# A change to a kernel

A Trainium2 kernel in raw Bass. Each change is traced through the code before it is run; then its result is given, and at the end why.

## The inputs

From the reference program:

~~~python
D_MODEL = 1024
BATCH = 1
SEQ = 512
DEPTH = 1
CHUNK = 64
MAX_STREAM_CHUNKS = 64
POOL_WINDOWS = (2, 4, 8, 16)
POOL_GROUPS = len(POOL_WINDOWS)
D_POOL = D_MODEL // 2
POOL_GW = D_POOL // POOL_GROUPS
D_CONV = D_MODEL // 2
CONV_WIDTH = 31
N_HEADS = 8
QK_NOPE = 64
QK_ROPE = 32
V_HEAD = 64
Q_LORA = 384
KV_LORA = 256
ROPE_THETA = 10000.0
Q_BLOCK = 128
N_BRANCH = 3
OFF_CONV = D_POOL
OFF_Q = OFF_CONV + 2 * D_CONV
OFF_KV = OFF_Q + Q_LORA
OFF_KR = OFF_KV + KV_LORA
OFF_GATE = OFF_KR + QK_ROPE
D_IN = OFF_GATE + N_BRANCH * D_MODEL
IN_SPLITS = (OFF_CONV, OFF_Q, OFF_KV, OFF_KR, OFF_GATE)
N_EXPERTS = 16
N_GROUPS = 4
EXPERTS_PER_GROUP = N_EXPERTS // N_GROUPS
TOPK_GROUPS = 1
TOP_K = 2
D_EXPERT = 512
MOE_BLOCK = 128
D_PLE = 256
DEEPNORM_ALPHA = (2 * DEPTH) ** 0.25
DEEPNORM_BETA = (8 * DEPTH) ** -0.25
LN_EPS = 1e-5
RMS_EPS = 1e-6
DEPTH_2 = 2
N_EVEN = (DEPTH_2 + 1) // 2
N_ODD = DEPTH_2 // 2
ALPHA = (2 * DEPTH_2) ** 0.25
BETA = (8 * DEPTH_2) ** -0.25
def setup_inputs(seed=0):
    out = dict(first_inputs(seed))
    for name, value in second_inputs(seed + 1).items():
        if name != "x":
            out[name + "_2"] = value
    return out
def setup_inputs(seed=0):
    import zlib
    import numpy as np
    out = dict(_drawn_inputs(seed))
    spreads = {}
    factors = {'conv_ln_b': 3.173,
     'q_norm_g': 5.097,
     'kv_norm_g': 4.255,
     'ssm_conv_b_2': 8.0,
     'ssm_d_2': 3.714,
     'ssm_norm_g_2': 8.0,
     'ffn_conv_b_2': 8.0}
    for name, (base, spread) in spreads.items():
        noise = np.random.default_rng([zlib.crc32(name.encode()), seed]).standard_normal(out[name].shape)
        drawn = base * np.exp(spread * noise) if base else spread * noise
        out[name] = jnp.asarray(drawn.astype(out[name].dtype))
    for name, factor in factors.items():
        out[name] = (out[name] * factor).astype(out[name].dtype)
    return out
~~~

## The kernel

This version passes the check below. Parts that the changes do not touch are left out, as marked.

~~~python
from contextlib import ExitStack
import numpy as np
import concourse.bass as bass
from concourse import mybir
F32 = mybir.dt.float32
I32 = mybir.dt.int32
ALU = mybir.AluOpType
ACT = mybir.ActivationFunctionType
AX = mybir.AxisListType
P = 128
S = 512
D = 1024
C8 = D // P
NT = S // P
# ... lines 15 to 31 left out
NEG = -1e30
TWO_PI = 2.0 * np.pi
MAGIC = 1.5 * 2.0 ** 23
STAGES = [("in", 19, 5), ("uq", 3, 8), ("uk", 1, 4), ("uv", 1, 0), ("att", 0, 4 * HEADS1),
          ("branch", 24, 0), ("wout", 12, 12), ("pg", 6, 6), ("ple", 4, 16),
# ... lines 37 to 43 stand in the diff
def starts(rows, k):
    out, at = {}, 0
    for row in rows:
        out[row[0]] = at
        at += row[k]
    return out, at
SLAB0, NSLABS = starts(STAGES, 1)
# ... lines 51 to 56 stand in the diff
       ("ssm_norm_g", 8), ("ffn_conv0", 132), ("ffn_conv1", 132), ("ffn_b0", 44), ("ffn_b1", 44),
       ("lnm0_g", 8), ("lnm0_b", 8), ("lnm1_g", 8), ("lnm1_b", 8), ("lnf0_g", 8), ("lnf0_b", 8),
       ("lnf1_g", 8), ("lnf1_b", 8), ("dt_bias", 1), ("a_log", 1), ("b_f", 1), ("router_bias", 16),
       ("router", 128), ("w_dt", 128), ("w_f", 128), ("pool_w", 512)]
PAR0, NPAR = starts(PAR, 1)
CST = [("mean_d", 128), ("ln_eps", 1), ("rms_eps", 1), ("zero", 1), ("one", 1),
       ("ident", 128), ("ones", 128), ("mean_p", 128), ("mask_fox", 128), ("mask_mla", 128), ("mask_ssd", 128), ("invcnt", 64),
# ... lines 64 to 66 left out
NFIRST = CST0["ident"]
# ... lines 68 to 71 left out
MOE = dict(XG=0, XST=2048, YO=4096, SGB=6144, ACTB=6656, ACTT=7168, PG=7680, XTK=11776, SEL=15872, MT=17920,
           YG=22016, PLE=31712)
# ... lines 74 to 78 left out
class Count:
    def __init__(self, sem):
        self.sem, self.n, self.i, self.per = sem, 0, None, 0
    def inc(self, ins):
        ins.then_inc(self.sem, 1)
        self.n += 1
    def now(self, back=0):
        return self.n - back if self.i is None else self.i * self.per + (self.n - self.first * self.per - back)
    def enter(self, i, per, first=0):
        self.i, self.per, self.base, self.first = i, per, self.n, first
# ... lines 89 to 95 left out
def build(nc, w_stream, x, p, positions, par, cst, sel16, x_tok, y_slots, out):
    with ExitStack() as ctx:
        def sb(name, cols, dt=F32):
            return ctx.enter_context(nc.sbuf_tensor(name, [P, cols], dt))
        def sem(name):
            return ctx.enter_context(nc.semaphore(name))
        ring = sb("ring", NS * SLAB * P)
        Xt, Rt, SQt = sb("X", C8 * S), sb("R", C8 * S), sb("SQ", C8 * S)
        X, R, SQ = (t[:, :].rearrange("p (c s) -> p c s", s=S) for t in (Xt, Rt, SQt))
# ... lines 105 to 109 left out
        bank = [ctx.enter_context(nc.psum_tensor(f"bank{i}", [P, S], F32)) for i in range(8)]
        slab_full = [sem(f"slab_full{i}") for i in range(NS)]
        slab_used = sem("slab_used")
        e_full, e_used = [sem(f"e_full{i}") for i in range(ES)], sem("e_used")
        e_mfull, e_afull, x_index, pool_waited = (
            sem(n) for n in ("e_mfull", "e_afull", "x_index", "pool_waited"))
        e_mout, e_aout = [sem(f"e_mout{i}") for i in range(4)], [sem(f"e_aout{i}") for i in range(4)]
        m_full, a_full = sem("m_full"), sem("a_full")
        m_out = [sem(f"m_out{i}") for i in range(4)]
        a_out = [sem(f"a_out{i}") for i in range(4)]
        constants_loaded, first_loaded, warm = sem("constants_loaded"), sem("first_loaded"), sem("warm")
        x_loaded = [sem(f"x_loaded{n}") for n in range(len(X_PARTS))]
        loaded, p_loaded, sel_loaded = sem("loaded"), sem("p_loaded"), sem("sel_loaded")
        dve_step, act_step = sem("dve_step"), sem("act_step")
        ln_centred, ln_rstd, ln_scaled = sem("ln_centred"), sem("ln_rstd"), sem("ln_scaled")
        ln_squared, ln_done = sem("ln_squared"), sem("ln_done")
        r_centred, r_squared, r_sums, r_mean2, r_var, r_std, r_scaled, x_done = (
            sem(n) for n in ("r_centred", "r_squared", "r_sums", "r_mean2", "r_var", "r_std", "r_scaled", "x_done"))
        conv_in, pads_zero, pool_mixed, rope_q, k_rope, k_rope_in = (
            sem("conv_in"), sem("pads_zero"), sem("pool_mixed"), sem("rope_q"), sem("k_rope"), sem("k_rope_in"))
        att_q, att_v, att_masked, att_max, att_rs, att_prob = (
            sem(n) for n in ("att_q", "att_v", "att_masked", "att_max", "att_rs", "att_prob"))
        merged = sem("merged")
        b_full = [sem(f"b_full{n}") for n in range(2)]
        b_prod, b_copy, b_sum, b_out, b_weights, b_inputs = (
            sem(n) for n in ("b_prod", "b_copy", "b_sum", "b_out", "b_weights", "b_inputs"))
        routed, xtok_sent, slots_known, experts_known, slots_split, table_known = (
            sem(n) for n in ("routed", "xtok_sent", "slots_known", "experts_known", "slots_split", "table_known"))
        tok_sum, y_filled, gate_done, r_early, in_gate = (
            sem(n) for n in ("tok_sum", "y_filled", "gate_done", "r_early", "in_gate"))
        half_summed, half_centred, half_squared, half_squares, half_scaled, half_done = (
            sem(n) for n in ("half_summed", "half_centred", "half_squared", "half_squares", "half_scaled", "half_done"))
        xg_loaded, yo_sent = [sem(f"xg_loaded{n}") for n in range(2)], [sem(f"yo_sent{n}") for n in range(2)]
        yg_loaded = [sem(f"yg_loaded{n}") for n in range(2 * NT)]
        sc_in, sc_y, xbc_conv, xbc_done, dt_e, dt_ln, a_neg, dt_ready = (
            sem(n) for n in ("sc_in", "sc_y", "xbc_conv", "xbc_done", "dt_e", "dt_ln", "a_neg", "dt_ready"))
        ssd_dx, ssd_prev, ssd_l, ssd_e, ssd_m, ssd_d, ssd_u, dte = (
            sem(n) for n in ("ssd_dx", "ssd_prev", "ssd_l", "ssd_e", "ssd_m", "ssd_d", "ssd_u", "dte"))
        ffn_conv, ffn_g, ffn_silu = sem("ffn_conv"), sem("ffn_g"), sem("ffn_silu")
        st_prod, st_copy, st_sum, st_out, st_weights, st_inputs = (
            sem(n) for n in ("st_prod", "st_copy", "st_sum", "st_out", "st_weights", "st_inputs"))
        f_e, f_ln, f_cum, f_rows, f_ones, acs_twice = (
            sem(n) for n in ("f_e", "f_ln", "f_cum", "f_rows", "f_ones", "acs_twice"))
        out_done = sem("out_done")
        def pc(name, j=0, rows=slice(0, P)):
            return part[rows, PAR0[name] + j:PAR0[name] + j + 1]
        def column(i, per, base):
            return part[:, base:base + 1] if i is None else part[:, bass.ds(i * per + base, 1)]
        def pmat(name, k, w):
            return part[:, PAR0[name] + k * w:PAR0[name] + (k + 1) * w]
        def cm(name, w=P, rows=slice(0, P)):
            return cstt[rows, CST0[name]:CST0[name] + w]
        def ar(at, n, w=S, rows=slice(0, P)):
            return arena[rows, at:at + n * w].rearrange("p (c s) -> p c s", s=w)
        ident, ones, mean_p, mean_d = cm("ident"), cm("ones"), cm("mean_p"), cm("mean_d")
# ... lines 165 to 174 left out
        SGB, ACTB, ACTT = (arena[:, _o[n]:_o[n] + S] for n in ("SGB", "ACTB", "ACTT"))
        PG, XTK, YG, MT = ar(_o["PG"], 8), ar(_o["XTK"], 4, D), ar(_o["YG"], 2 * NT, D), ar(_o["MT"], 4, D)
# ... lines 177 to 200 left out
        def down_tile(b, last=False):
            return 4 * b + (2 if last else 4)
# ... lines 203 to 208 left out
        def down_slab(b, last=False):
            return 12 * b + (8 if last else 16)
# ... lines 211 to 215 left out
        ZS, XBC, BT, CBS = ar(_s["ZS"], 8), ar(_s["XBC"], 12), ar(_s["BT"], 2), ar(_s["CB"], 2)
# ... lines 217 to 219 left out
        DT, DTE, ACS, TK = (arena[:, _s[n]:_s[n] + S] for n in ("DTV", "DTE", "ACS", "TK"))
# ... lines 221 to 225 left out
        H = S // 2
# ... lines 227 to 256 left out
        STAGE_SLABS = {"in": (SLAB0["in"] + 5, 2), "gates": (SLAB0["branch"], 2), **{n: (SLAB0[n], 2) for n in ("s_in", "up0", "down0", "fqk", "up1", "down1")}}
# ... lines 258 to 309 left out
        RNORM = {name: dict(index=n, first=T0[stage] + {"sout": 4, "down0": -4, "down1": -4}.get(stage, 0), alpha=alpha)
                 for n, (name, stage, alpha) in enumerate((
                     ("ln1", "wout", ALPHA1), ("lnm0", "sout", ALPHA2), ("lnf0", "down0", ALPHA2),
                     ("lnm1", "fout", ALPHA2), ("lnf1", "down1", ALPHA2)))}
        DOWN_OF = {"lnf0": "down0", "lnf1": "down1"}
        HALF = (slice(0, H), slice(H, S))
# ... lines 316 to 318 left out
        def r_tile(name, m, h):
            return RNORM[name]["first"] + (m if m < 4 else m + 4 * h)
        def r_square(name, m, h):
            return 12 * RNORM[name]["index"] + (m if m < 4 else m + 4 * h) + 1
        def done(name, h, k):
            if name in RNORM:
                return x_done, 16 * RNORM[name]["index"] + 8 * h + k + 1
            return half_done, 16 * LN[name]["index"] + 8 * h + k + 1
# ... lines 327 to 332 left out
            return T0["ple"] + (m if m < 4 else 4 + 6 * h + PLE_HALF[h].index((0, m)))
        def pairs(v, j, h):
            return v[:, 2 * j:2 * j + 2, HALF[h]]
        def twice(v):
            return v.rearrange("p (o s) -> p o s", o=1).to_broadcast([P, 2, H])
# ... lines 338 to 343 stand in the diff
        def m_ready(eng, t, i=None, per=0):
            eng.wait_ge(m_full, lin(i, per, t + 1))
        def a_ready(eng, t, i=None, per=0):
            eng.wait_ge(a_full, lin(i, per, t + 1))
        def m_read(eng, t, i=None, per=0):
            eng.wait_ge(m_out[t % 4], lin(i, per // 4, t // 4 + 1))
        def a_read(eng, t, i=None, per=0):
            eng.wait_ge(a_out[t % 4], lin(i, per // 4, t // 4 + 1))
# ... lines 352 to 363 left out
        def abank(t):
            return bank[4 + t % 4]
        @block.sync
        def _(sp):
            for n, (h, k0, k1) in enumerate(X_PARTS):
                sp.dma_start(X[:, k0:k1, HALF[h]], x[k0 * P:k1 * P, HALF[h]].rearrange("(c p) s -> p c s", p=P))\
# ... lines 370 to 381 left out
            def run(first, last, back):
                rounds = (last - first) // NS
                with sp.Fori(0, rounds) as i:
                    for slab in range(first, first + NS):
                        load(slab, i * NS + (slab - back), i, NS)
                for slab in range(first + rounds * NS, last):
# ... lines 388 to 394 left out
            sp.wait_ge(a_full, A0["att"] + 4 * HEADS1)
            for r in range(12):
                if r - 2 in BPLAIN:
                    sp.wait_ge(a_full, proj_tile(2 * (r - 2) + 1) + 1)
# ... lines 399 to 431 left out
            for h in range(2):
                for k in range(C8):
                    sp.wait_ge(*done("lnf1", h, k))
                    sp.dma_start(out[k * P:(k + 1) * P, HALF[h]], X[:, k, HALF[h]]).then_inc(out_done, 16)
            sp.wait_ge(out_done, 2 * 16 * C8)
        @block.tensor
        def _(pe):
# ... lines 439 to 476 left out
            def stats(name, waits=(), between=None):
# ... lines 478 to 481 left out
                if n["ln"]:
# ... lines 483 to 487 left out
                    mm.then_inc(a_full, 1)
# ... lines 489 to 497 left out
                mm.then_inc(a_full, 1)
            def provisional_mean(name):
# ... lines 500 to 505 left out
                pe.matmul(abank(t)[:, :], mean_p, R[:, 0], start=True, stop=True).then_inc(a_full, 1)
            def half_mean(name, h):
# ... lines 508 to 520 left out
                mm.then_inc(a_full, 1)
            def half_mean_square(name, h):
# ... lines 523 to 531 left out
                mm.then_inc(a_full, 1)
            def r_stats(name, h):
# ... lines 534 to 540 left out
                pe.matmul(abank(t)[:, 0:H], mean_d, R[:, 7, HALF[h]], start=False, stop=True).then_inc(a_full, 1)
                pe.wait_ge(r_squared, r_square(name, 7, h))
                pe.matmul(abank(t + 1)[:, 0:H], mean_d, square_of(7)[:, HALF[h]], start=False, stop=True)\
                    .then_inc(a_full, 1)
# ... lines 545 to 563 left out
            def four_by_halves(t0, name, between):
                n0 = st["n"]
                for h in range(2):
                    for j in range(4):
# ... lines 568 to 572 left out
                        for k in range(C8):
                            if j == 0:
                                pe.wait_ge(*done(name, h, k))
# ... lines 576 to 585 left out
            def attention(name, first, second, third=None, fourth=None):
# ... lines 587 to 597 left out
                def transposes(h, i=None):
                    pe.wait_ge(att_prob, lin(i, 8, 4 * (a["h0"] + h + 1)))
                    for n, blocks in enumerate((((0, 0), (1, 0), (2, 0), (3, 0)), ((1, 1), (2, 1), (3, 1)),
# ... lines 601 to 603 left out
                        for m, (q, k) in enumerate(blocks):
                            tr = pe.transpose(abank(t)[:, m * P:(m + 1) * P],
                                              a["PR"][:, 4 * (h % 2) + q, k * P:(k + 1) * P], ident)
                        tr.then_inc(a_full, 1)
                def values(h, i=None):
# ... lines 609 to 612 left out
                    for n, blocks in enumerate((((0, 0, 0), (1, 1, 512)),
# ... lines 614 to 620 left out
                        mm.then_inc(a_full, 1)
# ... lines 622 to 645 left out
            def products_of(stage, norm, between=None):
# ... lines 647 to 665 left out
                def eight_products():
                    for h in range(2):
                        for n in range(4):
# ... lines 669 to 674 left out
                            for k in range(C8):
                                if n == 0:
                                    pe.wait_ge(*done(norm, h, k))
# ... lines 678 to 697 left out
                def product(p, out, w, v, start, used=0, normed=False, between=None):
                    for n, k in enumerate(chunk_pairs(p)):
                        if normed:
                            pe.wait_ge(*done(norm, 0, 2 * k))
# ... lines 702 to 790 left out
            def latent_values():
                for t in range(NT):
                    a_read(pe, A0["uv"] + t - 4)
                for k in range(2):
                    w = weights(4)
                    for t in range(NT):
                        mm = pe.matmul(abank(A0["uv"] + t)[:, :], CKV[:, k, t * P:(t + 1) * P], w,
                                       start=(k == 0), stop=(k == 1))
                        signal(mm, a_full if k == 1 else None)
            def pool_mixes():
                for g in range(4):
# ... lines 802 to 804 left out
                    pe.matmul(abank(t)[:, :], pmat("pool_w", g, P), UP[:, g, 16:16 + S], start=True, stop=True)\
                        .then_inc(a_full, 1)
# ... lines 807 to 809 left out
            def projection(n):
# ... lines 811 to 818 left out
                mm.then_inc(a_full, 1)
# ... lines 820 to 822 left out
            def branch_product(p, q):
# ... lines 824 to 835 left out
                def inputs(o, part):
                    return lambda k: v[:, k, o, HALF[part]]
                if q == 1:
                    if p == 0:
                        for n in range(4):
                            a_read(pe, A0["att"] + 4 * HEADS1 - 4 + n)
                        for out in (b, c):
                            pe.matmul(out, ident, cstt[:, 0:H], start=True, stop=True)
# ... lines 844 to 873 left out
                              None if p in (0, 8) else lambda q: branch_product(p - 1, q))
                st["n"] += 2
                if p == 7:
                    pe.wait_ge(b_out, 4 * branch_number(6) + 3)
                    stats("convln", [(merged, 1)], lambda: projections(7))
# ... lines 879 to 912 stand in the diff
                a_read(pe, t - 4)
                for q in range(NT):
                    for r in range(q + 1):
                        pe.matmul(abank(t)[:, 16 * q:16 * q + 16], cm("before") if r == q else ones,
                                  KIN[:, 16 * r:16 * r + 16], start=(r == 0), stop=(r == q))
# ... lines 918 to 920 left out
                mm.then_inc(a_full, 1)
            def slot_table():
                t = A0["slots"]
# ... lines 924 to 927 left out
                mm.then_inc(a_full, 1)
            four_by_halves(T0["pg"], "ln1", {(0, 0): stats_and_route, (0, 3): route_on, (1, 0): count,
# ... lines 930 to 942 left out
            def x_transposes(b, i=None):
                pe.wait_ge(xg_loaded[b % 2], lin(i, 16, 16 * (b // 2 + 1)))
                for n in range(3):
# ... lines 946 to 948 left out
                    for j in range(3 * n, min(3 * n + 3, C8)):
                        tr = pe.transpose(abank(t)[:, (j - 3 * n) * P:(j - 3 * n + 1) * P],
                                          XG[:, b % 2, j * P:(j + 1) * P], ident)
                    tr.then_inc(e_afull, 1)
            def act_transposes(b, i=None):
# ... lines 954 to 956 left out
                for j in range(4):
                    tr = pe.transpose(abank(t)[:, j * P:(j + 1) * P], ACTB[:, j * P:(j + 1) * P], ident)
                tr.then_inc(e_afull, 1)
            def up(b, half, i=None):
                if half == 0:
                    for n in range(3):
                        ea_read(pe, xt_tile(b) + n, i)
                wide(gate_tile(b) + half, [XST[:, C8 * (b % 2) + k] for k in range(C8)], up_slab(b) + 4 * half, i)
            def down(b, i=None, last=False):
                ea_read(pe, actt_tile(b), i)
                for half in range(2):
                    wide(down_tile(b, last) + half, [ACTT[:, k * P:(k + 1) * P] for k in range(4)],
                         down_slab(b, last) + 2 * half, i)
            def block_of_slots(b, i=None):
                up(b, 0, i)
                act_transposes(b - 1, i)
                x_transposes(b + 1, i)
                up(b, 1, i)
# ... lines 975 to 981 stand in the diff
            tile(pg_tile(4), Xr)
            tile(pg_tile(5), Xr, within=(5, first_transposes))
            for m in (2, 3, 4):
                m_read(pe, pg_tile(m))
            up(0, 0)
# ... lines 987 to 1002 left out
            def ple_half(h, between={}):
                n0 = st["n"]
                for j, (gate, m) in enumerate(PLE_HALF[h]):
# ... lines 1006 to 1011 left out
                    for k, v in enumerate(chunks):
                        at = ((slab % NS) * SLAB + block + k) * P
                        mm = pe.matmul(mbank(t)[:, 0:H], ring[:, at:at + P], v[:, HALF[h]],
# ... lines 1015 to 1021 left out
            def token_transposes(h):
                pe.wait_ge(tok_sum, 2 * h + 2)
                for j in range(4):
                    t = A0[f"mout{h}"] + j
                    a_read(pe, t - 4)
                    for n in range(4):
                        k, q = 2 * j + n // 2, 2 * h + n % 2
                        tr = pe.transpose(abank(t)[:, n * P:(n + 1) * P], MT[:, q, k * P:(k + 1) * P], ident)
                    tr.then_inc(a_full, 1)
# ... lines 1031 to 1035 left out
            def sixteen_rows(name, w):
                t = A0[name]
                a_read(pe, t - 4)
                for k in range(C8):
                    r = 64 * (k % 2)
                    mm = pe.matmul(abank(t)[r:r + 16, :], pmat(w, k, 16), X[:, k], start=(k < 2), stop=(k >= C8 - 2))
                mm.then_inc(a_full, 1)
# ... lines 1043 to 1045 left out
            def sout_first(count):
                for at in range(first_done[0], first_done[0] + count):
# ... lines 1048 to 1055 left out
                first_done[0] += count
# ... lines 1057 to 1067 left out
            for n, src in enumerate((ACS, DT, DTE)):
                for c in range(NT):
                    tr = pe.transpose(abank(t)[:, 64 * n + 16 * c:64 * n + 16 * c + 16],
                                      src[0:16, c * P:(c + 1) * P], ident[0:16, 0:16])
            tr.then_inc(a_full, 1)
            sout_first(2)
            pe.wait_ge(xbc_done, 12)
            for g in range(2):
                t = A0["btok"] + g
                a_read(pe, t - 4)
                for c in range(NT):
                    tr = pe.transpose(abank(t)[:, c * P:(c + 1) * P], XBC[:, 8 + g, c * P:(c + 1) * P], ident)
                tr.then_inc(a_full, 1)
            for c in range(NT):
                for g in range(2):
                    t = A0["xtok"] + 2 * c + g
                    a_read(pe, t - 4)
                    for j in range(4):
                        tr = pe.transpose(abank(t)[:, j * P:(j + 1) * P], XBC[:, 4 * g + j, c * P:(c + 1) * P], ident)
                    tr.then_inc(a_full, 1)
                    if c:
                        sout_first(1)
            for g in range(2):
# ... lines 1091 to 1095 left out
                mm.then_inc(a_full, 1)
            a_read(pe, A0["btok"])
            a_read(pe, A0["btok"] + 1)
            for c in range(NT - 1):
                for g in range(2):
# ... lines 1101 to 1103 left out
                    pe.matmul(abank(t)[:, :], BT[:, g, c * P:(c + 1) * P], DX[:, 2 * c + g],
                              start=True, stop=True).then_inc(a_full, 1)
            def decays(j):
                for n in range(2):
# ... lines 1108 to 1111 left out
                    mm.then_inc(a_full, 1)
# ... lines 1113 to 1118 left out
            for j in range(C8):
# ... lines 1120 to 1141 left out
                mm.then_inc(a_full, 1)
# ... lines 1143 to 1202 left out
        def _(act):
# ... lines 1204 to 1210 left out
            def normalise(name, between=None):
# ... lines 1212 to 1214 left out
                act.activation(STD[:, :], abank(t)[:, :], ACT.Sqrt, bias=cm(n["eps"], 1),
                               scale=1.0 / (n["c"] * P)).then_inc(a_out[t % 4], 1)
# ... lines 1217 to 1260 left out
            def half_deviation(name, h):
                t = A0[f"{name}_{h}"] + 1
                a_ready(act, t)
                act.activation(STD[:, HALF[h]], abank(t)[:, 0:H], ACT.Sqrt, bias=cm("ln_eps", 1))\
                    .then_inc(a_out[t % 4], 1)
# ... lines 1266 to 1277 left out
            def attention(name, early, later=None):
# ... lines 1279 to 1289 left out
                def transposed(h, n, i=None):
                    t, at, w = transposed_tile(name, h, n), (0, 512, 896)[n], (512, 384, 384)[n]
                    a_ready(act, t, i, 8)
                    act.activation(a["PTS"][h % 2][:, at:at + w], abank(t)[:, 0:w], ACT.Copy).then_inc(a_out[t % 4], 1)
                def output(h, n, i=None):
# ... lines 1295 to 1297 left out
                    act.activation(o, abank(t)[:, 0:H], ACT.Copy).then_inc(a_out[t % 4], 1)
# ... lines 1299 to 1342 left out
            act.activation(SIN, RT[:, 0], ACT.Sin, bias=cm("zero", 1)).then_inc(act_step, 1)
            act.activation(COS, RT[:, 1], ACT.Sin, bias=cm("zero", 1)).then_inc(act_step, 1)
            step.n = 2
            def copies(stage, p, i=None, behind=None):
                a, e, b, c = (st_bank(stage, n)[:, 0:H] for n in range(4))
                act.wait_ge(st_prod, st_at("prod", stage, p, 1, i))
                act.activation(b, a, ACT.Copy).then_inc(st_copy, 1)
# ... lines 1350 to 1352 left out
                act.activation(PROD[stage], e, ACT.Copy).then_inc(st_copy, 1)
# ... lines 1354 to 1358 left out
                act.activation(c, b, ACT.Copy).then_inc(st_copy, 1)
                if behind:
                    behind(3)
            def outputs(stage, p, first, second, i=None, free1=None, free2=None, fn=ACT.Copy,
# ... lines 1363 to 1368 left out
                act.activation(first[:, 0:H], a, fn, **of1).then_inc(st_out, 1)
                act.wait_ge(st_prod, st_at("prod", stage, p, 6, i))
                act.activation(first[:, H:S], b, fn, **of1).then_inc(st_out, 1)
# ... lines 1372 to 1382 left out
            act.activation(UP[:, 3, 16:16 + S], mbank(t)[:, :], ACT.Copy).then_inc(m_out[t % 4], 1)
# ... lines 1384 to 1407 left out
            def split_heads(dst, t, j, scale):
                m_ready(act, t)
                act.activation(dst[0:64, 2 * j], mbank(t)[0:64, :], ACT.Copy, scale=scale).then_inc(act_step, 1)
                act.activation(dst[0:64, 2 * j + 1], mbank(t)[64:128, :], ACT.Copy, scale=scale)\
# ... lines 1412 to 1416 left out
            def latent_values():
                for k in range(4):
                    t = A0["uv"] + k
                    a_ready(act, t)
                    act.activation(ATT["att"]["V"][:, k], abank(t)[:, :], ACT.Copy).then_inc(a_out[t % 4], 1)
            def pooled_chunks():
                for g in range(4):
                    t = A0["poolw"] + g
                    a_ready(act, t)
                    act.activation(ZB[:, g], abank(t)[:, :], ACT.Identity, bias=cm("zero", 1),
                                   scale=pc("pool_scale", g)).then_inc(a_out[t % 4], 1)
                act.wait_ge(*done("ln_in", 1, C8 - 1))
                spare = NB - LEAST
                act.dma_start(y_slots[LEAST:NB].rearrange("b p (c s) -> p b c s", s=S),
                              X[:, 0:2].rearrange("p (o c) s -> p o c s", o=1).to_broadcast([P, spare, 2, S]))\
# ... lines 1432 to 1444 left out
            def branch_copy(p, q):
# ... lines 1446 to 1448 left out
                if q == 1:
                    if j:
                        act.wait_ge(b_out, 4 * j - 1)
                    act.activation(b, a, ACT.Copy).then_inc(b_copy, 1)
                elif q == 2:
                    if j:
                        act.wait_ge(b_sum, 2 * j)
                    act.activation(BPROD, e, ACT.Copy).then_inc(b_copy, 1)
                else:
                    if j:
                        act.wait_ge(b_out, 4 * j)
                    act.activation(c, b, ACT.Copy).then_inc(b_copy, 1)
            for p in range(12):
                if p == 8:
                    squares("convln")
                    normalise("convln", lambda: copies("gates", 8))
                else:
# ... lines 1466 to 1482 stand in the diff
                m_ready(act, t)
                act.activation(PG[:, m, cs], mbank(t)[:, 0:cs.stop - cs.start], ACT.Sigmoid).then_inc(m_out[t % 4], 1)
            for m in range(6):
                ple_gate(m)
            def silu(b, i=None):
# ... lines 1488 to 1491 left out
                act.activation(SGB, ebank(t)[:, :], ACT.Silu).then_inc(e_mout[t % 4], 1)
            def send(b, i=None, last=False):
                t = down_tile(b, last)
# ... lines 1495 to 1498 left out
            def finish(b, i=None, last=False):
                t = actt_tile(b)
                ea_ready(act, t, i)
                act.activation(ACTT, abank(t)[:, :], ACT.Copy).then_inc(e_aout[t % 4], 1)
                if b:
                    send(b - 1, i)
                t = down_tile(b, last)
# ... lines 1506 to 1508 left out
                act.activation(YO[:, b % 2, 0:S], ebank(t)[:, :], ACT.Copy).then_inc(e_mout[t % 4], 1)
# ... lines 1510 to 1534 left out
            def log1p_in(b, src_tile, bias):
                t = A0[src_tile]
                a_ready(act, t)
                act.activation(b[0:16, 0], abank(t)[0:16, :], ACT.Identity, bias=pc(bias, 0, slice(0, 16)))
                act.activation(b[0:16, 5], abank(t)[64:80, :], ACT.Copy).then_inc(a_out[t % 4], 1)
# ... lines 1540 to 1545 left out
            def to_ends():
                act.wait_ge(dte, 1)
                for c in range(NT):
                    last = ACS[0:16, (c + 1) * P - 1:(c + 1) * P]
                    ins = act.activation(DTE[0:16, c * P:(c + 1) * P], ACS[0:16, c * P:(c + 1) * P], ACT.Exp,
                                         bias=last, scale=-1.0)
# ... lines 1552 to 1559 left out
            for n in range(4):
                act.wait_ge(st_prod, ST["s_in"]["prod"] + n + 1)
                act.activation((IN1, IN2)[n % 2][:, n // 2], st_bank("s_in", n)[:, :], ACT.Copy).then_inc(st_out, 1)
# ... lines 1563 to 1593 left out
            act.activation(TK[:, 0:192], abank(t)[:, 0:192], ACT.Copy).then_inc(a_out[t % 4], 1)
            for g in range(2):
                t = A0["btok"] + g
                a_ready(act, t)
                act.activation(BT[:, g], abank(t)[:, :], ACT.Copy).then_inc(a_out[t % 4], 1)
            for g in range(2):
                t = A0["cb"] + g
                a_ready(act, t)
                act.activation(CBS[:, g], abank(t)[:, :], ACT.Copy).then_inc(a_out[t % 4], 1)
            for n in range(6):
                t = A0["state"] + n
                a_ready(act, t)
                act.activation(SQ[:, n], abank(t)[:, :], ACT.Copy).then_inc(a_out[t % 4], 1)
# ... lines 1607 to 1623 left out
            def ffn(layer, after):
# ... lines 1625 to 1636 left out
                for n in range(4):
                    act.wait_ge(st_prod, ST[stage]["prod"] + n + 1)
                    act.activation(FP[:, n, 2:2 + S], st_bank(stage, n)[:, :], ACT.Copy).then_inc(st_out, 1)
# ... lines 1640 to 1684 left out
            for q in range(NT):
                t = T0["fv"] + q
                m_ready(act, t)
                act.activation(ATT["fatt"]["V"][:, q, 0:S], mbank(t)[:, :], ACT.Copy).then_inc(m_out[t % 4], 1)
            def more_values():
                for q in range(NT):
                    t = A0["fv"] + q
                    a_ready(act, t)
                    act.activation(ATT["fatt"]["V"][:, q, S:2 * S], abank(t)[:, :], ACT.Copy).then_inc(a_out[t % 4], 1)
# ... lines 1694 to 1697 left out
        def _(dve):
# ... lines 1699 to 1701 left out
            def norm_dve(name, between=None):
                n = NORMS[name]
                t = A0[name]
                if n["ln"]:
# ... lines 1706 to 1712 left out
                    dve.engine_nop().then_inc(a_out[t % 4], 1)
# ... lines 1714 to 1723 left out
            def attention(name):
# ... lines 1725 to 1748 left out
                def transposed(h, i=None):
                    t = transposed_tile(name, h, 1)
                    a_ready(dve, t, i, 8)
                    dve.tensor_copy(a["PTS"][h % 2][:, 512:896], abank(t)[:, 0:384]).then_inc(a_out[t % 4], 1)
# ... lines 1753 to 1768 left out
            def sums_of_weights(stage, p, i=None):
                first, each = STAGE_SLABS[stage]
# ... lines 1771 to 1810 left out
            def sums_of_inputs(stage, norm):
                t0 = ST[stage]["inputs"]
                lo, hi = XE[:, :, :, 0:H], XE[:, :, :, H:S]
                dve.wait_ge(*done(norm, 1, 6))
                dve.tensor_tensor(TS[:, 0], lo[:, :, 0], hi[:, :, 0], ALU.subtract).then_inc(st_inputs, 1)
                dve.wait_ge(*done(norm, 1, 7))
# ... lines 1817 to 1822 left out
            def residual_norm(name, last_gate=None):
# ... lines 1824 to 1828 left out
                def shift(m):
# ... lines 1830 to 1836 left out
                    else:
                        ins.then_inc(a_out[t0 % 4], 1)
# ... lines 1839 to 1859 left out
                def variance(h):
# ... lines 1861 to 1865 left out
                    dve.engine_nop().then_inc(a_out[t % 4], 1)
                def centre_chunk(k, h):
# ... lines 1868 to 1871 left out
                    else:
                        ins.then_inc(a_out[t % 4], 1)
# ... lines 1874 to 2000 left out
            def half_centre(name, h):
# ... lines 2002 to 2007 left out
                dve.engine_nop().then_inc(a_out[t % 4], 1)
# ... lines 2009 to 2023 left out
            def x_sums(h):
# ... lines 2025 to 2029 left out
                dve.tensor_tensor(half_sums(h), half_sums(h), pairs(X, 2, h), ALU.add).then_inc(half_summed, 1)
# ... lines 2031 to 2094 left out
            for p in range(7):
# ... lines 2096 to 2109 left out
                if p == 6:
                    dve.wait_ge(act_step, 2)
# ... lines 2112 to 2165 left out
            def merge(n):
# ... lines 2167 to 2175 left out
                dve.tensor_tensor(RT[:, m % 2], abank(t)[:, :], g, ALU.mult).then_inc(a_out[t % 4], 1)
# ... lines 2177 to 2269 left out
                    dve.wait_ge(ln_done, norm_done("convln", 3))
                    sums_of_branch_inputs(2)
            merge(22)
            sync()
            dve.engine_nop().then_inc(merged, 1)
            merge(23)
            sync()
            dve.engine_nop().then_inc(merged, 1)
            dve.wait_ge(y_filled, 16)
            residual_norm("ln1")
            a_read(dve, A0["route"])
            rb = part[:, PAR0["router_bias"]:PAR0["router_bias"] + 16]
            for q in range(NT):
                c = slice(16 * q, 16 * q + 16)
                step.inc(dve.tensor_tensor(SEL[:, c], AFF[:, c], rb, ALU.add))
            step.inc(dve.memset(CMP[:, :], 0.0))
            def order(src, n):
# ... lines 2287 to 2295 left out
                step.inc(dve.tensor_reduce(RANK[:, 0:4 * n], c4, AX.X, ALU.add))
# ... lines 2297 to 2304 left out
            step.inc(dve.tensor_reduce(GSC[:, 0:16], SEL[:, 64:128].rearrange("p (g e) -> p g e", e=4), AX.X, ALU.add))
# ... lines 2306 to 2312 left out
            step.inc(dve.tensor_reduce(GSC[:, 0:4], AFF[:, 0:64].rearrange("p (q e) -> p q e", e=16), AX.X, ALU.add))
# ... lines 2314 to 2321 left out
            t = A0["count"]
            a_ready(dve, t)
# ... lines 2324 to 2326 left out
            step.inc(dve.tensor_reduce(DTMP[:, 0:16], CNT[:, 0:64].rearrange("p (j e) -> p e j", e=16), AX.X, ALU.add))
# ... lines 2328 to 2336 left out
            step.inc(dve.tensor_reduce(BEXP, BCMP.rearrange("p (b e) -> p b e", e=16), AX.X, ALU.add))
# ... lines 2338 to 2341 left out
            step.inc(dve.tensor_reduce(RCNT, RTMP, AX.X, ALU.add))
# ... lines 2343 to 2350 left out
            ins.then_inc(a_out[t % 4], 1)
# ... lines 2352 to 2392 left out
            dve.engine_nop().then_inc(a_out[t % 4], 1)
# ... lines 2394 to 2401 left out
            def product(b, i=None):
# ... lines 2403 to 2407 left out
                dve.tensor_tensor(ACTB, ebank(t)[:, :], SGB, ALU.mult).then_inc(e_mout[t % 4], 1)
# ... lines 2409 to 2451 left out
            def ln2_add(h):
                sync()
                t = A0[f"mout{h}"]
                for j in range(4):
                    a_ready(dve, t + j)
                    dve.tensor_tensor(pairs(R, j, h), pairs(R, j, h),
                                      abank(t + j)[:, :].rearrange("p (k s) -> p k s", s=H), ALU.add)\
                        .then_inc(a_out[(t + j) % 4], 1)
# ... lines 2460 to 2592 left out
            for c in range(NT):
                for g in range(2):
# ... lines 2595 to 2603 left out
                    dve.tensor_tensor(XDT[:, c, g * 512:g * 512 + 512].rearrange("p (h f) -> p h f", f=64), src,
                                      by_head(1), ALU.mult).then_inc(a_out[t % 4], 1)
# ... lines 2606 to 2609 left out
            def finish_pair(j):
                t = pair_tile(j)
                a_ready(dve, t)
                dve.scalar_tensor_tensor(out=YY[:, 8 + j], in0=XBC[:, j], scalar=pc("ssm_d", j), in1=abank(t)[:, :],
                                         op0=ALU.mult, op1=ALU.add).then_inc(a_out[t % 4], 1)
                a_read(dve, t)
                dve.tensor_tensor(YY[:, 8 + j], YY[:, 8 + j], ZS[:, j], ALU.mult).then_inc(sc_y, 1)
            for j in range(C8):
                for h in (2 * j, 2 * j + 1):
# ... lines 2619 to 2628 left out
                    dve.engine_nop().then_inc(a_out[t % 4], 1)
# ... lines 2630 to 2757 left out
        def _(pool):
# ... lines 2759 to 2831 left out
            pool.wait_ge(a_full, A0["ln2_1"])
# ... lines 2833 to 2890 left out
        at = off[6] + g * D
# ... lines 2892 to 2901 left out
    for at in (0, 4 * D, 3 * D):
# ... lines 2903 to 3019 left out
~~~

## The check

Each version is built for the chip and then run in the instruction-level simulator with its race detector on. The run must end, and the outputs must be finite and agree with the reference within bounds. A version can fail by a data race, a semaphore race, a deadlock, NaN or inf, wrong values, a read of memory that it has not written, or a refusal by the build. The simulator fills memory that was never written with NaN and refuses most reads of bytes that still belong to an earlier tile. The race detector takes semaphore waits and drains, with what follows from them, as order. Queue order serves between TensorE's matmuls and transposes, except in the row-tile case below; on another engine it does not order a compute instruction's write after an earlier compute instruction's read, whatever the distance. It also counts as data races, when nothing orders them, two engines on one PSUM bank and 32-partition quadrant, reads included; two matmuls from different row tiles of one tiling mode into one bank and quadrant; and two Pool instructions in which different Q7 cores both read or both write the same 16 partitions, the cores being counted from each operand's start partition. A wait on an engine's compute instruction covers its earlier compute instructions. Most reads of SBUF or PSUM bytes last written under another tensor's name are refused, padding included.

## Change 1, to the kernel above

~~~diff
--- before.py
+++ after.py
@@ -37,7 +37,7 @@
           ("s_in", 44, 0), ("sout", 20, 16), ("up0", 44, 0), ("down0", 34, 8), ("fqk", 16, 0), ("fv", 8, 4),
           ("fatt", 0, 4 * FOX_H), ("fout", 12, 12), ("up1", 44, 0), ("down1", 34, 8)]
 AUX = [("ln_in_0", 2), ("ln_in_1", 2), ("qrms", 1), ("kvrms", 1), ("uv", 4), ("poolw", 4), ("att", 4 * HEADS1), ("convln", 4), ("proj", 2), ("ln1", 5),
-       ("route", 1), ("xtok1", 8), ("count", 1), ("slots", 1), ("mout0", 4), ("ln2_0", 2), ("mout1", 4), ("ln2_1", 2),
+       ("logits", 2), ("xtok1", 9), ("count", 1), ("slots", 1), ("mout0", 4), ("ln2_0", 2), ("mout1", 4), ("ln2_1", 2),
        ("dt", 1), ("acst", 1), ("btok", 2), ("xtok", 8), ("cb", 2),
        ("state", 6), ("head", 25), ("grms1", 1), ("lnm0", 5), ("lnf0", 5), ("f", 1),
        ("fv", 4), ("fatt", 4 * FOX_H), ("lnm1", 5), ("lnf1", 5)]
@@ -51,6 +51,7 @@
 T0, _ = starts(STAGES, 2)
 A0, _ = starts(AUX, 1)
 A0["grms0"] = A0["head"] + 22
+A0["route"] = A0["xtok1"] + 4
 PAR = [("ln_in_g", 8), ("ln_in_b", 8), ("b_gate", 24), ("pool_scale", 4), ("conv_dw", 4 * TAPS), ("conv_b", 4),
        ("conv_ln_g", 4), ("conv_ln_b", 4), ("q_norm_g", 3), ("kv_norm_g", 2), ("ln1_g", 8), ("ln1_b", 8),
        ("ln2_g", 8), ("ln2_b", 8), ("sc_conv", 24), ("ssm_conv", 48), ("ssm_conv_b", 12), ("ssm_d", 8),
@@ -338,6 +339,9 @@
         def half_sums(h):
             return pairs(SQ, 1, 1 - h)
         LN = {"ln_in": dict(index=0, src=X), "ln2": dict(index=1, src=R)}
+        def xtok_tile(n):
+            return A0["xtok1"] + (n if n < 4 else n + 1)
+        LOGITS = SGB
         def proj_tile(n):
             return A0["convln"] + n - 13 if n < 16 else A0["proj"] + n - 22
         block = ctx.enter_context(nc.Block())
@@ -879,34 +883,42 @@
             projections(11)
             pe.wait_ge(merged, 2)
             out_tiles("ln1", [MG[:, k] for k in range(C8)], "gates", late=(merged, 3))
-            def route(q):
+            def logits(h):
+                t = A0["logits"] + h
+                a_read(pe, t - 4)
+                for k in range(C8):
+                    pe.wait_ge(*done("ln1", h, k))
+                    r = 64 * (k % 2)
+                    mm = pe.matmul(abank(t)[r:r + 16, 0:H], pmat("router", k, 16), X[:, k, HALF[h]],
+                                   start=(k < 2), stop=(k >= C8 - 2))
+                mm.then_inc(a_full, 1)
+            def route():
                 t = A0["route"]
-                if q == 0:
+                a_read(pe, t - 4)
+                for h in range(2):
+                    a_read(pe, A0["logits"] + h)
+                for q in range(NT):
+                    for r in (0, 64):
+                        mm = pe.matmul(abank(t)[:, 16 * q:16 * q + 16], LOGITS[r:r + 16, q * P:(q + 1) * P],
+                                       ident[r:r + 16, r:r + 16], start=(r == 0), stop=(r == 64))
+                mm.then_inc(a_full, 1)
+            def x_by_token(first, last):
+                for n in range(first, last):
+                    q, half = n // 2, n % 2
+                    t = xtok_tile(n)
                     a_read(pe, t - 4)
-                for k in range(C8):
-                    if q in (0, 2):
-                        pe.wait_ge(*done("ln1", q // 2, k))
-                    mm = pe.matmul(abank(t)[:, 16 * q:16 * q + 16], X[:, k, q * P:(q + 1) * P],
-                                   pmat("router", k, 16), start=(k == 0), stop=(k == C8 - 1))
-                if q == NT - 1:
-                    mm.then_inc(a_full, 1)
-            def x_by_token():
-                for q in range(NT):
-                    for half in range(2):
-                        t = A0["xtok1"] + 2 * q + half
-                        a_read(pe, t - 4)
-                        for j in range(4):
-                            tr = pe.transpose(abank(t)[:, j * P:(j + 1) * P], X[:, 4 * half + j, q * P:(q + 1) * P],
-                                              ident)
-                        tr.then_inc(a_full, 1)
+                    for j in range(4):
+                        tr = pe.transpose(abank(t)[:, j * P:(j + 1) * P], X[:, 4 * half + j, q * P:(q + 1) * P],
+                                          ident)
+                    tr.then_inc(a_full, 1)
             def stats_and_route():
                 r_stats("ln1", 1)
-                route(0)
-                route(1)
+                logits(0)
             def route_on():
-                route(2)
-                route(3)
-                x_by_token()
+                logits(1)
+                x_by_token(0, 4)
+                route()
+                x_by_token(4, 8)
             def count():
                 t = A0["count"]
                 pe.wait_ge(routed, 1)
@@ -975,7 +987,7 @@
                 down(b - 1, i)
             def first_transposes():
                 for n in range(6, C8):
-                    a_read(pe, A0["xtok1"] + n)
+                    a_read(pe, xtok_tile(n))
                 a_read(pe, A0["count"])
                 a_read(pe, A0["slots"])
                 x_transposes(0)
@@ -1466,17 +1478,24 @@
                     copies("gates", p, None, None if p == 0 else lambda q: branch_copy(p - 1, q))
                 gate_outputs(p)
             residual_norm("ln1")
+            for h in range(2):
+                t = A0["logits"] + h
+                a_ready(act, t)
+                act.activation(LOGITS[0:16, HALF[h]], abank(t)[0:16, 0:H], ACT.Copy).then_inc(act_step, 1)
+                act.activation(LOGITS[64:80, HALF[h]], abank(t)[64:80, 0:H], ACT.Copy).then_inc(a_out[t % 4], 1)
+            def x_by_token(first, last):
+                for n in range(first, last):
+                    t, q, half = xtok_tile(n), n // 2, n % 2
+                    a_ready(act, t)
+                    act.activation(XTK[:, q, half * S:(half + 1) * S], abank(t)[:, :], ACT.Copy)\
+                        .then_inc(a_out[t % 4], 1)
+            x_by_token(0, 4)
             t = A0["route"]
             a_ready(act, t)
             act.activation(AFF[:, 0:64], abank(t)[:, 0:64], ACT.Sigmoid).then_inc(a_out[t % 4], 1)
-            for q in range(NT):
-                for half in range(2):
-                    t = A0["xtok1"] + 2 * q + half
-                    a_ready(act, t)
-                    act.activation(XTK[:, q, half * S:(half + 1) * S], abank(t)[:, :], ACT.Copy)\
-                        .then_inc(a_out[t % 4], 1)
+            x_by_token(4, 8)
             for n in range(4, 8):
-                a_read(act, A0["xtok1"] + n)
+                a_read(act, xtok_tile(n))
             act.dma_start(x_tok.rearrange("(q p) d -> p q d", p=P), XTK).then_inc(xtok_sent, 16)
             def ple_gate(m, h=0):
                 t, cs = pg_tile(m, h), HALF[h] if m >= 6 else slice(0, S)
~~~

### Trace

**Step 1. The hunks.**
- AUX: `("route", 1), ("xtok1", 8)` becomes `("logits", 2), ("xtok1", 9)`. Aux tile numbers, and with them `abank` and `a_out` indices, shift for all later rows.
- `A0["route"] = A0["xtok1"] + 4`: the route tile sits inside the xtok1 run.
- `xtok_tile(n)` skips that slot; `LOGITS = SGB`, an arena region of 512 columns.
- TensorE: `logits(h)` writes `abank(t)[r:r + 16, 0:H]`; `route()` contracts `LOGITS[r:r + 16, ...]` with `ident[r:r + 16, r:r + 16]`; `x_by_token(first, last)` is split around it.
- `first_transposes` waits on `xtok_tile(n)`.
- ScalarE: two copies per half into `LOGITS`, incrementing `act_step` and `a_out`; `x_by_token` is split around the sigmoid; the final waits use `xtok_tile(n)`.

**Step 2. Tile numbers.** With a = A0["att"] + 4·HEADS1 and A0["att"] = 2+2+1+1+4+4 = 14, a mod 4 = 2. Then convln = a, proj = a+4, ln1 = a+6, logits = a+11, xtok1 = a+13, count = a+22, slots = a+23.
- logits h=0: a+11, mod 4 = 1, bank 5. h=1: a+12, mod 4 = 2, bank 6.
- xtok n=0..3: a+13..a+16, mod 4 = 3,0,1,2, banks 7,4,5,6.
- route: a+17, mod 4 = 3, bank 7.
- xtok n=4..7: a+18..a+21, mod 4 = 0,1,2,3.

Do the counters stay in step? TensorE issues logits 0, logits 1, xtok 0..3, route, xtok 4..7, each with one `then_inc(a_full, 1)`, in ascending tile order. ScalarE consumes in the same order with one `a_out[t % 4]` increment per tile. `a_ready` waits `a_full >= t + 1` and `a_read` waits `a_out[t % 4] >= t // 4 + 1`; both match.

The total before "count" rises from 9 to 11, so later tiles move by two banks. The printed users go through `abank(t)` and `t % 4`, and `lin(i, per // 4, t // 4 + 1)` holds for any offset when per is a multiple of 4. Code that names banks 4 to 7 directly, if any, is left out.

**Step 3. `logits(h)`.** Operands: stationary `pmat("router", k, 16)` is [128, 16], moving `X[:, k, HALF[h]]` is [128, 256], output 16 partitions by 256 fp32, inside one bank.
- k=0: r=0, start. k=1: r=64, start. k=2..5: neither flag. k=6 and k=7: stop.

Does the second start wipe the first group's written-bits? The Trainium skill, PSUM — Partial Sum Buffer, states that a first matmul clears bits only over the quadrants it writes. k=0 clears quadrant 0 and k=1 clears quadrant 2, so the groups are independent. Both use all 128 rows, so they are column tiles of one row tile, on different quadrants.

Inputs are ordered by `pe.wait_ge(*done("ln1", h, k))`. The bank is freed by `a_read(pe, t - 4)`, for tiles a+7 and a+8 of ln1. Nothing is open here.

**Step 4. The copies into `LOGITS`.** For h=0, `a_ready(act, a+11)` precedes reads of partitions 0..15 and 64..79, columns 0..255, all written by `logits(0)`. Each copy keeps its start partition. The increment of `a_out` rides on the second copy, and a wait on it covers the first. After h=1, rows 0..15 and 64..79 hold all 512 columns under the name arena, before `route()` reads them behind `a_read(pe, A0["logits"] + h)`.

Is arena 6144..6656 free at this time? Its earlier users are in left-out lines. The later write in `silu`, `act.activation(SGB, ...)`, follows `a_ready(act, t)` for route in ScalarE's stream, so TensorE's reads of `LOGITS` are complete by then.

**Step 5. The two extra `act_step` increments.** Printed waits are `dve.wait_ge(act_step, 2)`, long before, and the counter set by `step.n = 2`. The new increments are raw and bypass `step.n`. Whether a later wait counts absolute values is decided in left-out lines.

**Step 6. Cycle check.** PE's xtok n=2 (a+15) waits for the read of a+11, and n=3 (a+16) for a+12. ScalarE does both after its `residual_norm("ln1")`, which depends on `r_stats("ln1", 1)`, issued earlier on PE. Route (a+17) waits for a+13, copied by ScalarE's `x_by_token(0, 4)` before the sigmoid. Tile a+21 waits for a+17, released by the sigmoid. Every wait points to a lower tile, so no cycle forms among these lines.

**Step 7. `route()` by hand.** After three `a_read` waits, eight matmuls go out with no wait between them, all into bank 7.
- q=0, r=0: stationary `LOGITS[0:16, 0:128]`, moving `ident[0:16, 0:16]`, output `abank(t)[:, 0:16]`, start.
- q=0, r=64: stationary `LOGITS[64:80, 0:128]`, moving `ident[64:80, 64:80]`, the same output, accumulating.
- q=1: the same pair on columns 16..31. q=3: columns 48..63, with the only increment on the last matmul.

The arithmetic is sound in program order: the transposed even-k partial plus the transposed odd-k partial. Each start clears bits only after the previous q has finished its group, and data stays.

Which row tiles do these use? The Trainium skill, TensorE: Matmul & The Clock Gate, states that the row position comes from where the operands start in SBUF, and that small-K matmuls in distinct row groups run concurrently. K is 16 for both, starting at partition 0 and at partition 64: two different row tiles of the same tiling mode. M is 128, so both write all four quadrants of bank 7, and even the same bytes.

What orders them? Only the TensorE queue; the loop `for r in (0, 64):` holds no wait and no drain. The check grants queue order between TensorE instructions except across row tiles, and counts two matmuls from different row tiles of one mode into one bank and quadrant as a race. The Trainium skill, PSUM — Partial Sum Buffer, also leaves that synchronisation to software. The very first pair, q=0, conflicts on every schedule.

**Step 8. The moved waits.** For the `x_tok` DMA, n=4..7 map to a+18..a+21, one per `a_out` index, and ScalarE's earlier copies are covered. `first_transposes` waits on a+20 and a+21, then count (a+22) and slots (a+23): residues 2,3,0,1, all four banks. The removed `route(q)` carried the `done("ln1", ...)` waits, which `logits(0)` and `logits(1)` now hold ahead of the transposes of X. `a_read(dve, A0["route"])` follows the new tile number.

**Step 9. Weighing.** Counters, operands and wait chains hold on the printed lines. The reuse of SGB and the extra `act_step` increments cannot be settled from them and are only possible faults. The pair of matmuls at rows 0 and 64 into bank 7 in `route()` is unordered on every schedule. The forecast is a data race, a PSUM bank conflict between row tiles at q=0.

Verdict before the run: it fails with a data race (chance of passing: 7 in 100).

### Result

The version failed with a data race.

~~~text
PsumBankConflict: PSUM bank conflict (core 0): PE WRITE(bank7) and the earlier PE WRITE(bank7) both use PSUM bank 7, partitions 0-31, and nothing orders them: the earlier instruction is PE instruction #1183 and engine PE is only synchronized with PE instructions through #1170. PSUM collision: two Tensor Engine matmuls from different row tiles (stationary operands at SBUF partitions 0 and 64, tiling mode 32x128) write the same PSUM bank quadrant (partitions 0-127 and 0-127) without ordering. The PE array runs different row tiles of one tiling mode concurrently; on trn2 this is NRT error 1004 (PSUM_COLLISION) at 4 or more fp32 columns per matmul and silently wrong sums at 1-2 columns.
Prior Instruction I-2822 :  PE Matmult wait:S[a_out2]>=15 out=[dt.float32@bank7_set:[[512, 128], [1, 16]]] in=[dt.float32@cstt_set+132:[[1254, 16], [1, 16]], dt.float32@arena_set+6144:[[32800, 16], [1, 128]]] start_tensor_calc=True stop_tensor_calc=False tile_size=(32, 128) tile_position=(0, 0) 
Current Instruction I-2823 :  PE Matmult out=[dt.float32@bank7_set:[[512, 128], [1, 16]]] in=[dt.float32@cstt_set+80452:[[1254, 16], [1, 16]], dt.float32@arena_set+2105344:[[32800, 16], [1, 128]]] start_tensor_calc=False stop_tensor_calc=True tile_size=(32, 128) tile_position=(64, 0) 
~~~

## Trying a fix

Step 7 found it: PE #1183, I-2823, is `route()`'s q=0, r=64 matmul, and I-2822 its r=0 partner, both on bank7. A repair must keep one row tile; summing all eight chunks at partitions 0 to 15 in `logits` needs no extra semaphore or memory.

~~~diff
--- before.py
+++ after.py
@@ -889,7 +889,6 @@
                 for k in range(C8):
                     pe.wait_ge(*done("ln1", h, k))
-                    r = 64 * (k % 2)
-                    mm = pe.matmul(abank(t)[r:r + 16, 0:H], pmat("router", k, 16), X[:, k, HALF[h]],
-                                   start=(k < 2), stop=(k >= C8 - 2))
+                    mm = pe.matmul(abank(t)[0:16, 0:H], pmat("router", k, 16), X[:, k, HALF[h]],
+                                   start=(k == 0), stop=(k == C8 - 1))
                 mm.then_inc(a_full, 1)
             def route():
@@ -899,7 +898,6 @@
                     a_read(pe, A0["logits"] + h)
                 for q in range(NT):
-                    for r in (0, 64):
-                        mm = pe.matmul(abank(t)[:, 16 * q:16 * q + 16], LOGITS[r:r + 16, q * P:(q + 1) * P],
-                                       ident[r:r + 16, r:r + 16], start=(r == 0), stop=(r == 64))
+                    mm = pe.matmul(abank(t)[:, 16 * q:16 * q + 16], LOGITS[0:16, q * P:(q + 1) * P],
+                                   ident[0:16, 0:16], start=True, stop=True)
                 mm.then_inc(a_full, 1)
             def x_by_token(first, last):
@@ -1482,6 +1480,5 @@
                 t = A0["logits"] + h
                 a_ready(act, t)
-                act.activation(LOGITS[0:16, HALF[h]], abank(t)[0:16, 0:H], ACT.Copy).then_inc(act_step, 1)
-                act.activation(LOGITS[64:80, HALF[h]], abank(t)[64:80, 0:H], ACT.Copy).then_inc(a_out[t % 4], 1)
+                act.activation(LOGITS[0:16, HALF[h]], abank(t)[0:16, 0:H], ACT.Copy).then_inc(a_out[t % 4], 1)
             def x_by_token(first, last):
                 for n in range(first, last):
~~~

All four `route()` matmuls now use rows 0 to 15, so queue order serves, and each writes its own 16 columns. `logits` becomes one accumulation group per half. The `a_full` and `a_out` counts stay, and the two raw `act_step` increments go. What remains is a fault the first one hid: a later use of SGB, or left-out code that counts on the old tile numbers. That risk is moderate. Chance of passing: 80 in 100.

The patched version passed the check.

The run confirms that one row tile cures the fault, though not on a chip. The patch gives up the pairing of even and odd chunks in `logits`. Dropping the copies of rows 64..79 and the two `act_step` increments was not tested alone. One slip in the try's cause: the message says "the earlier instruction is PE instruction #1183", which is I-2822, the r=0 matmul, not I-2823. The try's "must keep one row tile" is also too strong: a wait at each change of row tile on the completion of the matmul before it, or a bank for each row tile with a later sum, would meet the rule as well (neither was run).

## Why change 1 failed

The deciding rule comes from the check and from the Trainium skill, PSUM — Partial Sum Buffer: different row tiles of one tiling mode run concurrently, so software must keep them from writing one bank and quadrant at the same time. Before the change, `route(q)` contracted `X[:, k, ...]` over all 128 rows, so its matmuls shared a row tile and queue order served.

A run on the chip would be at risk too: the skill reports error 1004 at four or more fp32 columns per matmul, and these write 16 (not run on a chip).

The trace in hindsight. Step 7 decided it, and its rule held. Step 2's bank for the route tile held as well: `HEADS1` is in left-out lines, but it enters as a multiple of 4, and 14 + 17 = 31 gives residue 3, bank 7.

Steps 4 and 5 left two doubts on left-out lines. The patched version still copies into rows 0..15 of `LOGITS`, so the reuse of `SGB` passes the check for those rows; rows 64..79 are no longer written there. It also drops the two raw `act_step` increments.

To carry over. When a change issues matmuls from different row tiles of one tiling mode, accumulating or not, check whether two of them write one PSUM bank and quadrant with no wait that orders them, since TensorE queue order does not separate row tiles.
